# A change to a kernel

A Trainium2 kernel in raw Bass. Each change is traced through the code before it is run; then its result is given, and at the end why.

## The inputs

From the reference program:

~~~python
D_MODEL = 2048
BATCH = 1
SEQ = 256
DEPTH = 1
DEC_BATCH = 8
DEC_SEQ = 4
PAST_LEN = 1024
PAGE_SIZE = 128
D_MIX = D_MODEL
D_SSD = D_MIX // 2
SSD_HEAD_DIM = 64
SSD_HEADS = D_SSD // SSD_HEAD_DIM
SSD_GROUPS = 2
SSD_STATE = 128
SSD_CONV = 4
SSD_CHUNK = 128
CONV_DIM = D_SSD + 2 * SSD_GROUPS * SSD_STATE
D_ATT = D_MIX - D_SSD
ATT_HEAD_DIM = 128
ATT_HEADS = D_ATT // ATT_HEAD_DIM
Q_BLOCK = 128
SB_BIAS_INIT = -7.0
D_FF = 5632
FFN_CONV = 3
IN_DIM = D_SSD + CONV_DIM + SSD_HEADS + 3 * D_ATT
EPS = 1e-6
kernel_name = 'hybrid_ssd_stickbreak_convffn_step'
~~~

The reference program's inputs, by name, type and shape:

~~~text
x_prompt: float32 [1, 256, 2048]
x_sample: float32 [8, 4, 2048]
c_prompt: float32 [1, 2048]
c_sample: float32 [8, 2048]
cache_k: float32 [1, 80, 128, 8, 128]
cache_v: float32 [1, 80, 128, 8, 128]
page_table: int32 [8, 8]
state_ssm: float32 [1, 8, 16, 64, 128]
state_conv: float32 [1, 8, 3, 1536]
state_ffn_conv: float32 [1, 8, 2, 11264]
w_ada: float32 [1, 2048, 12288]
b_ada: float32 [1, 12288]
g_pre_mix: float32 [1, 2048]
g_post_mix: float32 [1, 2048]
g_pre_ffn: float32 [1, 2048]
g_post_ffn: float32 [1, 2048]
w_in: float32 [1, 2048, 5648]
conv_w: float32 [1, 4, 1536]
conv_b: float32 [1, 1536]
dt_bias: float32 [1, 16]
a_log: float32 [1, 16]
d_skip: float32 [1, 16]
g_ssd_norm: float32 [1, 1024]
sb_bias: float32 [1, 8]
w_out: float32 [1, 2048, 2048]
w_ffn_in: float32 [1, 2048, 11264]
ffn_conv_w: float32 [1, 3, 11264]
ffn_conv_b: float32 [1, 11264]
w_ffn_out: float32 [1, 5632, 2048]
~~~

## The kernel

This version passes the check below. Parts that the changes do not touch are left out, as marked.

~~~python
from contextlib import ExitStack
import concourse.bass as bass
from concourse import mybir
F32 = mybir.dt.float32
F32R = mybir.dt.float32r
I32 = mybir.dt.int32
ALU = mybir.AluOpType
ACT = mybir.ActivationFunctionType
ds = bass.ds
P = 128
SSD_CHUNK = 128
KCONV = 4
# ... lines 13 to 43 left out
class Ring:
    def __init__(self, kinds, turns, depths):
# ... lines 46 to 48 left out
        for u, kind in enumerate(kinds):
# ... lines 50 to 58 left out
def hybrid_step(nc, x_prompt, x_sample, c_prompt, c_sample, cache_k, cache_v, page_table, state_ssm, state_conv,
# ... lines 60 to 64 left out
    NB, LS, _ = x_sample.shape
    TS = NB * LS
    T = SEQ + TS
    NT = SEQ // P
    KC = DM // P
    _, _, HS, PD, NS = state_ssm.shape
    DSSD = HS * PD
    SC = DSSD // P
    CD = conv_w.shape[2]
    XC = CD // P
    G = (CD - DSSD) // (2 * NS)
# ... lines 76 to 87 left out
    COL_DT = DSSD + CD
# ... lines 89 to 114 left out
    with ctx:
        BASE = -(-nc.sbuf_base // 32) * 32
        at = lambda name, shape, off, dt=F32: nc.alloc_sbuf_tensor_at(name, shape, dt, offset=BASE + off)
        CH = T * 4
        UNIT = QC * GC * 4
        WREG = RING * UNIT
# ... lines 121 to 140 left out
        later = keep("later", [P, P])
        cmask = keep("cmask", [P, 3 * P])
        sel = keep("sel", [HS, SC, P])
        zbias = keep("zbias", [P, NPG, HA, LS])
        cs = keep("cs", [P, KC * NSEQ + 32])
        small = keep("small", [P, 4 + HA + SC + NSEQ])
        dtb, nega, dskip, eps = (small[0:n, i:i + 1] for i, n in enumerate((HS, HS, HS, P)))
        sbb, dskE = small[:, 4:4 + HA], small[:, 4 + HA:4 + HA + SC]
        fourth = small[:, 4 + HA + SC:]
        incl_s = keep("incl_s", [TS, TS])
        later_s = keep("later_s", [TS, TS])
        before_s = keep("before_s", [TS, TS])
        seq_of = keep("seq_of", [TS, NB])
        gainT = keep("gainT", [P, KC, NSEQ])
        rT = keep("rT", [P, T])
        ptab = keep("ptab", [1, NB * NPG], I32)
        dA_tok = keep("dA_tok", [P, NT + 1, HS])
        dt_tok = keep("dt_tok", [P, NT + 1, HS])
        dend_tok = keep("dend_tok", [P, NT + 2, HS])
        D = cur[0]
        room = nc.sbuf_usable_end - BASE - D
        assert room >= 99840 + CH, room
        rawx, wlox = at("rawx", [P, QC, GC], D + 91648), at("wlox", [P, QC, GC], D + 91648, F32R)
        whi_in = [at(f"whi_in{j}", [P, QC, GC], off, F32R)
                  for j, off in enumerate((D + 18432, D + 26624, DEPTHS[1] * UNIT))]
        hhi = at("hhi", [P, 2, QC, T], D, F32R)
        hlo = at("hlo", [P, 2, QC, T], D + 8 * CH, F32R)
        sq0 = at("sq0", [P, KC, T], D)
        proj = at("proj", [P, PC, T], D + 32 * CH)
        xrow = at("xrow", [P, NT + 1, DM], D + 32 * CH)
        vrow = at("vrow", [P, 6, P], D + 61440)
        crow = at("crow", [NSEQ, DM], D + 64512)
        frow = at("frow", [P, 11, P], D + 72704)
        srow = at("srow", [P, 3, P], D + 78336)
        hf = at("hf", [P, QC, T], D + 91648)
        wdt = at("wdt", [P, KC, HS], D + 87552)
        arow = at("arow", [P, GC], D + 89600)
        dtraw = at("dtraw", [HS, T], D + 99840)
        pages = at("pages", [P, PLACES, HA, DH], D)
        kstage = at("kstage", [P, NT + 1, DATT], 0)
        vtok = at("vtok", [P, NT + 1, DATT], D + 87552)
        kt_a, kt_b = (at(n, [P, 2, HA, P], off) for n, off in (("kt_a", WREG), ("kt_b", 22528)))
        oT = at("oT", [P, AC, T], WREG + 8192)
        pz = [at(f"pz{k}", [P, 3 * P], D + 78336 + 1536 * k) for k in range(2)]
        pa = [at(f"pa{k}", [P, 3 * P], D + 84480 + 1536 * k) for k in range(2)]
        psp = [at(f"psp{k}", [P, 3 * P], D + 33792 + 1536 * k) for k in range(2)]
        pw = [at(f"pw{k}", [P, 3 * P], D + 81408 + 1536 * k) for k in range(2)]
        o_new = at("o_new", [P, HA, TS], WREG + 25088)
        dz, da, dsp = (at(n, [P, NPG, HA, LS], WREG + 26624 + 1024 * i) for i, n in enumerate(("dz", "da", "dsp")))
        dw = at("dw", [P, 2, NPG, HA, LS], WREG + 18432)
        ccol = at("ccol", [P, 3, 27, 4], WREG + 26624)
        cout = at("cout", [27 * 4, 3, P], WREG + 26624 + 1536)
        zrow = at("zrow", [P, 2, P], WREG + 17408)
        later_pages = at("later_pages", [P, NPG, HA, LS], WREG + 21504)
        qmask = at("qmask", [P, HA * (HQ + LS)], WREG + 22528)
        orow = at("orow", [P, 2, P], D + 32768)
        sp_new = at("sp_new", [TS, HA, TS], WREG + 30848)
        xc = at("xc", [P, XC, T], D)
        xraw = at("xraw", [P, XC, T], 0)
        ctmp = at("ctmp", [P, XC, TS], 13824)
        dtT, dA_T, t1, t2, t3 = (at(n, [HS, T], 15360 + CH * i) for i, n in enumerate(("dtT", "dA_T", "t1", "t2", "t3")))
        xdt_tok = at("xdt_tok", [P, NT + 1, DSSD], D + 87552)
        xde_s = at("xde_s", [TS, DSSD], D + 26112)
        B_tok = at("B_tok", [P, NT + 1, G, NS], D + 33792)
        yoff_s = at("yoff_s", [P, SC, TS], D + 32256)
        xde = at("xde", [P, 3, DSSD], D + 46080)
        yT = at("yT", [P, SC, T], D + 59904)
# ... lines 208 to 214 stand in the diff
        steps_s = at("steps_s", [TS, HS, TS], WREG + 4096)
        sco_s = at("sco_s", [TS, HS, TS], WREG + 24576)
        hnew = at("hnew", [P, 2, SC, NS], WREG)
        eaE = at("eaE", [P, SC, P + TS], WREG + 8192)
        cbm = at("cbm", [P, G, T], WREG + 28800)
        dec, sco = ([at(f"{n}{k}", [P, 2, NT, P], off) for k, off in enumerate(o)]
                    for n, o in (("dec", (D + 22016, D + 24064)), ("sco", (WREG + 20224, WREG + 22528))))
        h1T = at("h1T", [P, DSSD], D + 46080)
        acT = at("acT", [HS, T], WREG + 31104)
        bm_s = [at(f"bm_s{k}", [TS, G, NS], D + 30208 + 1024 * k) for k in range(2)]
        ytmp = at("ytmp", [P, SC, P], WREG + 15616)
        rg = at("rg", [P, G, T], D + 55296)
        sq1 = at("sq1", [P, SC, T], D + 46080)
        yhi = at("yhi", [P, SC, T], D, F32R)
        ylo = at("ylo", [P, SC, T], D + SC * CH, F32R)
        mT = at("mT", [P, KC, T], D + 16 * CH)
        sq2 = at("sq2", [P, KC, T], D + 32 * CH)
        h2f = at("h2f", [P, KC, T], D + 48 * CH)
        h2hi = at("h2hi", [P, KC, T], D, F32R)
        h2lo = at("h2lo", [P, KC, T], D + 16 * CH, F32R)
        fT = at("fT", [P, KC, T], D + 32 * CH)
        UP = SEQ + KFFN - 1 + NB * (LS + KFFN - 1)
        ghi = at("ghi", [P, MC, T], D + 55296, F32R)
        glo = at("glo", [P, MC, T], D + 59904, F32R)
        fw = at("fw", [P, 4, 2, MC], D + 64512)
        ug = at("ug", [P, MC, UP], D + 73728)
        uv = at("uv", [P, MC, UP], D + 78624)
        cg = at("cg", [P, MC, UP], D + 83520)
        cv = at("cv", [P, MC, UP], D + 88416)
        pcol = at("pcol", [P, 2 * FC, 2], D + 93312)
        gt = at("gt", [P, MC, T], D + 94016)
        x2tok = at("x2tok", [P, NT + 1, DM], D)
        fcomp = at("fcomp", [P, 11, P], D + 24576)
        FREE = ring.slot[len(ring.slot) - RING - 1]
        fstage = at("fstage", [P, 11, P], FREE * UNIT)
        ghi2 = at("ghi2", [P, MC, T], D + 65856, F32R)
        glo2 = at("glo2", [P, MC, T], D + 30208, F32R)
        fpstage = at("fpstage", [2 * FC, 2, P], D + 35840)
        fsq = at("fsq", [P, 2, T], D + 98624)
        fsum = at("fsum", [P, T], D + 64640)
        rtok = at("rtok", [P, NT + 2], D + 65792)
        gtok = at("gtok", [P, NT + 1, DM - GC], D + 73728)
        gf = at("gf", [P, 4, T], D + 94016)
        ps = ctx.enter_context(nc.psum_tensor("ps", [P, 8, 512], F32))
        def sem(name):
            return ctx.enter_context(nc.semaphore(name))
        raw_full = [sem(f"raw_full{j}") for j in range(DEPTHS[0])]
        hi_ready, lo_ready, w_used = sem("hi_ready"), sem("lo_ready"), sem("w_used")
        pair_full, pair_act, pair_dve = sem("pair_full"), sem("pair_act"), sem("pair_dve")
        ada_row, fold_full, mod_ready = sem("ada_row"), sem("fold_full"), sem("mod_ready")
        in_c, in_vec, in_ctx, in_x, in_misc = (sem(n) for n in ("in_c", "in_vec", "in_ctx", "in_x", "in_misc"))
        consts = sem("consts")
        pool_c, act_c, dve_c = sem("pool_c"), sem("act_c"), sem("dve_c")
        rows_T = sem("rows_T")
        rows_out, ctx_out = sem("rows_out"), sem("ctx_out")
        x_T, x_out = sem("x_T"), sem("x_out")
        c_ready = sem("c_ready")
        sq_ready, sum_ready, root_ready = sem("sq_ready"), sem("sum_ready"), sem("root_ready")
        xr_ready, hp_ready, hs_ready = sem("xr_ready"), sem("hp_ready"), sem("hs_ready")
        h_hi, h_lo = sem("h_hi"), sem("h_lo")
        dt_full, dt_out = sem("dt_full"), sem("dt_out")
        tok_full, ktok_out, vtok_out, tok_dma = sem("tok_full"), sem("ktok_out"), sem("vtok_out"), sem("tok_dma")
        ccol_ready, ccol_T, ccol_out, ccol_dma = sem("ccol_ready"), sem("ccol_T"), sem("ccol_out"), sem("ccol_dma")
        z_full, z_e, z_sp, tail_full, w_e, w_ready, o_full, o_out = (
            sem(n) for n in ("z_full", "z_e", "z_sp", "tail_full", "w_e", "w_ready", "o_full", "o_out"))
        z_na = sem("z_na")
# ... lines 281 to 292 left out
        h0_full = [sem(f"h0_full{j}") for j in range(3)]
        h0T_full, h0T_out, bm_ready, hn_full, hn_out, ys_full = (
            sem(n) for n in ("h0T_full", "h0T_out", "bm_ready", "hn_full", "hn_out", "ys_full"))
# ... lines 296 to 305 left out
        (dt_na, dt_act, dA_full, dA_ready, ac_full, ac_out, ac_exp, eaE_made,
         acE_full, xdt_full, xdt_out, B_full, bh_out, cbm_made, xde_made, yo_full, yo_out,
         z_silu, y_gated, ysq_ready, y_normed, f_add) = (
            sem(n) for n in ("dt_na", "dt_act", "dA_full", "dA_ready", "ac_full", "ac_out",
                             "ac_exp", "eaE_made", "acE_full", "xdt_full", "xdt_out", "B_full",
                             "bh_out", "cbm_made", "xde_made", "yo_full", "yo_out",
# ... lines 312 to 366 left out
            return wlo[:, ring.slot[u]]
        def high_of(g):
            return whi_in[g % HIGH][:] if g < QUARTERS * PROJ_GROUPS else whi[:, (2 * g + 1) % HIGH]
        def keys_of(n):
            return (kt_a, kt_b)[n % 4 // 2][:, n % 2]
        def smp(ap):
            return ap[:, :, SEQ:T].rearrange("p n (b t) -> p n b t", b=NB)
        def up_units(r, s):
            return BEFORE_FFN + RING * (2 * r + s + max(r - 1, 0))
        def down_units(r):
            return up_units(r + 1, 1) + RING if r + 1 < FC // MC else up_units(r, 1) + 2 * RING
        ADDED = 4 * (FC // MC - 1)
        PARTS = (slice(0, 2), slice(2, 4), slice(4, 8), slice(8, 12), slice(12, 16))
        block = ctx.enter_context(nc.Block())
        @block.sync
        def _(sp):
            pos = Place()
            def load(src):
                u = pos.u
                if ring.free[u]:
                    sp.wait_ge(w_used, ring.free[u])
                sp.dma_start(landed_at(u), src).then_inc(raw_full[ring.slot[u]], 16)
                pos.u += 1
            def rows(w, j, col):
                return w[j * QC * P:(j + 1) * QC * P, ds(col, GC)].rearrange("(q p) n -> p q n", p=P)
            def ada():
                group, j = divmod(pos.ada, RING)
                load(rows(w_ada_v, j, ADA_ORDER[group] * GC))
                pos.ada += 1
            for i in range(FIRST):
                ada()
            for kind in MIXER:
                if kind == "a":
                    ada()
                else:
                    q, g = product_of(pos.g)
                    load(rows(w_in_v, q, g * GC if g < ZX_GROUPS else COL_Q + (g - ZX_GROUPS) * GC))
                    pos.g += 1
            sp.wait_ge(w_used, BEFORE_OUT)
            sp.wait_ge(in_misc, 16 * 6)
            for i, (kind, n) in enumerate(PAGE_ORDER):
                place = PAGE_PLACE[i]
                if place in PAGE_PLACE[:i]:
                    old, last = PAGE_ORDER[max(j for j in range(i) if PAGE_PLACE[j] == place)]
                    if old == "k":
                        sp.wait_ge(kT_full, 2 * (last + 1))
                    else:
                        sp.wait_ge(page_summed, last + 1)
                pg = sp.value_load(ptab[0:1, n:n + 1], min_val=0, max_val=NPOOL - 1)
                cache = cache_k if kind == "k" else cache_v
                sp.dma_start(pages[:, place], cache[0][ds(pg, 1)].rearrange("o k h d -> (o k) h d"))\
                    .then_inc(page_full[place], 16)
            sp.wait_ge(page_summed, NPAGES - 2)
            sp.wait_ge(tok_dma, 16 * 6)
            def mixing(kinds):
                for kind in kinds:
                    if kind == "a":
                        ada()
                    else:
                        q, g = product_of(pos.g)
                        load(rows(w_out_v, q, g * GC))
                        pos.g += 1
            for b in range(NB):
                if b == 2:
                    sp.wait_ge(silu_done, 1)
                    sp.wait_ge(dA_full, 1)
                    mixing(OUTPUT[:EARLY])
# ... lines 434 to 439 stand in the diff
            for half in range(2):
                sp.wait_ge(hn_dma[half], 16 * (NB // 2))
            mixing(OUTPUT[EARLY:])
            def fo(r):
                for n in range(RING):
                    load(w_fo_v[r * GC:(r + 1) * GC, n * GC:(n + 1) * GC].rearrange("(q p) n -> p q n", p=P))
            def round_(r, out):
                for s in range(2):
                    for j in range(RING):
                        load(rows(w_fi_v, j, r * GC + s * DFF))
                if out:
                    fo(r - 1)
            for r in range(FC // MC):
                round_(r, r > 0)
            fo(FC // MC - 1)
            for n in range(2 * NT + 2):
                t, late = divmod(n, 2)
                cols = slice(DM - GC, DM) if late else slice(0, DM - GC)
                sp.wait_ge(y_ready, n + 1)
                if t < NT:
                    sp.dma_start(y_prompt[0, t * P:(t + 1) * P, cols], x2tok[:, t, cols]).then_inc(y_dma, 16)
                else:
                    sp.dma_start(y_sample.rearrange("b t d -> (b t) d")[:, cols], x2tok[0:TS, t, cols]).then_inc(y_dma, 16)
            sp.wait_ge(y_dma, 16 * (2 * NT + 2))
        @block.gpsimd
        def _(pool):
            c = Count(pool, pool_c)
            ge, fill = ALU.is_ge, 0.0
            pool.memset(cs[:], 0.0).then_inc(consts, 1)
            for m, v in ((ident, 0.0), (fourth, 0.0), (ones, 1.0), (incl, 1.0), (later, 1.0), (cmask, 1.0), (sel, 1.0), (incl_s, 1.0),
                         (later_s, 1.0), (before_s, 1.0), (seq_of, 1.0)):
                c.mark(pool.memset(m[:], v))
            c.settle()
            def keep_where(m, pattern, base, cm):
                c.mark(pool.affine_select(out=m, in_=m, compare_op=ge, fill=fill, base=base, pattern=pattern,
                                          channel_multiplier=cm))
            c.mark(pool.affine_select(out=ident[:], in_=ident[:], compare_op=ALU.not_equal, fill=1.0, base=0,
                                      pattern=[[-1, P]], channel_multiplier=1))
            def place(first):
                c.mark(pool.affine_select(out=fourth[:], in_=fourth[:], compare_op=ALU.not_equal, fill=1.0, base=-first,
                                          pattern=[[-1, NSEQ]], channel_multiplier=1))
            place(0)
            keep_where(incl[:], [[1, P]], 0, -1)
            keep_where(later[:], [[-1, P]], -1, 1)
            keep_where(cmask[:, 0:P], [[1, P]], -1, -1)
            keep_where(cmask[:, 2 * P:3 * P], [[1, P]], -1, -1)
            keep_where(sel[:], [[P, SC], [1, P]], 0, -PD)
            keep_where(incl_s[:], [[1, TS]], 0, -1)
            keep_where(later_s[:], [[-1, TS]], -1, 1)
            keep_where(before_s[:], [[1, TS]], -1, -1)
            keep_where(seq_of[:], [[-LS, NB]], 0, 1)
            c.settle()
            keep_where(sel[:], [[-P, SC], [-1, P]], PD - 1, PD)
            place(32)
            keep_where(incl_s[:], [[-LS, NB], [0, LS]], 0, 1)
            keep_where(later_s[:], [[-LS, NB], [0, LS]], 0, 1)
            keep_where(before_s[:], [[-LS, NB], [0, LS]], 0, 1)
            keep_where(seq_of[:], [[LS, NB]], LS - 1, -1)
            c.settle()
            place(64)
            keep_where(incl_s[:], [[LS, NB], [0, LS]], LS - 1, -1)
            keep_where(later_s[:], [[LS, NB], [0, LS]], LS - 1, -1)
            keep_where(before_s[:], [[LS, NB], [0, LS]], LS - 1, -1)
            c.settle()
            place(96)
            c.settle()
            c.link(pool.memset(eps[:], EPS))
# ... lines 507 to 544 left out
            pool.wait_ge(yo_out, 2)
            pool.dma_start(ssm_prompt[0, 0].rearrange("(c a) d n -> (a d) c n", a=P // PD), hnew[:, 1]).then_inc(ssm_dma, 16)
            for b in range(NB):
                pool.wait_ge(hn_out, b + 1)
                pool.dma_start(ssm_sample[0, b].rearrange("(c a) d n -> (a d) c n", a=P // PD), hnew[:, b % 2])\
# ... lines 550 to 588 left out
        def _(pe):
# ... lines 590 to 670 left out
            def sums(sq, chunks, bank):
                for n, k in enumerate(chunks):
# ... lines 673 to 773 left out
            def tail(k):
                pe.wait_ge(z_sp, k + 1)
                o, sp = ps[:, 6], psp[k % 2]
# ... lines 777 to 779 left out
                else:
                    mm(o[:, 0:3 * P], later[:], sp[:], start=True, stop=True)
                    i = mm(o[:, P:2 * P], ones[:], sp[:, 2 * P:3 * P], start=False, stop=True, skip_group_check=True)
# ... lines 783 to 942 left out
                if n == NPAGES + 8:
                    b_rows()
            pe.wait_ge(xdt_out, 3)
            pe.wait_ge(cbm_made, 1)
            def first_state():
                pe.wait_ge(bh_out, 1)
                pe.wait_ge(xde_made, 1)
                for g in range(G):
                    i = mm(ps[:, 6 + g, :], B_tok[:, 0, g, :], xde[:, 0, g * GCH * P:(g + 1) * GCH * P], start=True, stop=True)
                i.then_inc(yo_full, 1)
            def decays_of(bank, chunks):
                pe.wait_ge(bh_out, 2)
                for c in chunks:
                    i = mm(ps[:, bank, (c % 3) * (P + TS):(c % 3 + 1) * (P + TS)], sel[:, c, :], acT[:, P:T], start=True, stop=True)
                i.then_inc(acE_full, 1)
            def decay_sums(c):
                pe.wait_ge(steps_ready, c + 1 + (c >= 2))
                if c >= 2:
                    pe.wait_ge(dec_ready, c - 1 + (c >= 4))
                mm(ps[:, 4 * (c % 2), :], later[:], steps[c % 2][:].rearrange("p a t i -> p (a t i)"),
                   start=True, stop=True).then_inc(seg_full, 1)
            def sample_sums():
                pe.wait_ge(steps_ready, 3)
                mm(ps[0:TS, 1, :], later_s[:], steps_s[:].rearrange("p h i -> p (h i)"), start=True, stop=True)\
                    .then_inc(seg_full, 1)
            def y_diag(c):
                pe.wait_ge(sco_ready, c + 1 + (c >= 4))
                if c >= 2:
                    pe.wait_ge(yd_out, c - 1)
                for t in range(NT):
                    for a in range(2):
                        h = 2 * c + a
                        i = mm(ps[a * PD:(a + 1) * PD, 2 + c % 2, t * P:(t + 1) * P], xdt_tok[:, t, h * PD:(h + 1) * PD],
                               sco[c % 2][:, a, t, :], start=True, stop=True)
                i.then_inc(yd_full, 1)
            def y_samples():
                pe.wait_ge(sco_ready, 5)
                for c in range(SC):
                    for a in range(2):
                        h = 2 * c + a
                        i = mm(ps[a * PD:(a + 1) * PD, 1, c * TS:(c + 1) * TS], xdt_tok[0:TS, NT, h * PD:(h + 1) * PD],
                               sco_s[:, h, :], start=True, stop=True)
                i.then_inc(yd_full, 1)
            decay_sums(0)
            decay_sums(1)
            sample_sums()
            first_state()
            for c in range(SC):
                if c + 2 < SC:
                    decay_sums(c + 2)
                y_diag(c)
                if c == 1:
                    decays_of(6, range(0, 3))
                    decays_of(7, range(3, 6))
                if c == 3:
                    pe.wait_ge(eaE_made, 1)
                    decays_of(6, range(6, SC))
            y_samples()
            pe.wait_ge(eaE_made, 3)
            for c in range(SC):
                i = mm(ps[:, 4 + c // 4, (c % 4) * P:(c % 4 + 1) * P], h1T[:, c * P:(c + 1) * P],
                       xc[:, SC + G + c // GCH, P:2 * P], start=True, stop=True)
            i.then_inc(yo_full, 1)
            for c in range(SC):
                o = ps[:, 6 + c // 4, (c % 4) * P:(c % 4 + 1) * P]
                mm(o, xde[:, 1, c * P:(c + 1) * P], B_tok[:, 0, c // GCH, :], start=True, stop=False)
# ... lines 1009 to 1015 stand in the diff
                    pe.wait_ge(h0T_out, b)
# ... lines 1017 to 1033 stand in the diff
                           start=(b == 0), stop=(b == NB - 1), skip_group_check=True)
                i.then_inc(ys_full, 1)
            pe.wait_ge(ysrow_out, 1)
            for c in range(SC):
                g = c // GCH
                i = mm(ps[:, g, (c % GCH) * TS:(c % GCH + 1) * TS], ysrow[g * TS:(g + 1) * TS, (c % GCH) * P:(c % GCH + 1) * P],
                       ident[g * TS:(g + 1) * TS, g * TS:(g + 1) * TS], start=True, stop=True)
            i.then_inc(ys_T_full, 1)
            pe.wait_ge(hn_out, NB)
            pe.wait_ge(ov_lo, 2)
            for kind in OUTPUT:
                if kind == "a":
                    if pos.ada == FIRST + MIXER.count("a"):
                        pe.wait_ge(root_ready, 1 + G)
                    ada()
                else:
                    n = pos.g - QUARTERS * PROJ_GROUPS
                    if n == 2 * OUT_GROUPS:
                        pe.wait_ge(y_lo, 1)
                    product(lambda k: (yhi[:, k, :], ylo[:, k, :]) if k < SC else (ohi[:, k - SC, :], olo[:, k - SC, :]))
                    if n == 0:
                        pe.wait_ge(ysq_ready, 1)
                        for g in range(G):
                            sums(sq1, range(g * GCH, (g + 1) * GCH), 6 + g)
            fold()
            pe.wait_ge(pair_dve, ALL_DVE)
            norm_sums(sq2)
            norm_sums(sq2)
            def by_rows(bank0, xs, first, last):
                u, g = pos.u, pos.g
                low, high = low_of(u), high_of(g)
                pe.wait_ge(lo_ready, g + 1)
                for q in range(QC):
                    if q % 2 == 0:
                        pe.wait_ge(h_lo, 4 + q // 2 + 1)
                    xh, xl = xs(q)
                    for m in range(MC):
                        o, cols = ps[:, bank0 + m, 0:T], slice(m * P, (m + 1) * P)
                        mm(o, high[:, q, cols], xh, start=(q == 0), stop=False)
                        mm(o, high[:, q, cols], xl, start=False, stop=False)
                        i = mm(o, low[:, q, cols], xh, start=False, stop=False)
                i.then_inc(w_used, 1)
                pos.u += 1
                pos.g += 1
            def up(r, s):
                out0 = r if isinstance(r, int) else 2
                if out0 >= 2:
                    pe.wait_ge(f_add, 4 * r - 5 + s)
                elif r == 1:
                    pe.wait_ge(f_u, s + 1)
                for j in range(RING):
                    if r + s == 0 and j:
                        pe.wait_ge(h_lo, 4 + j + 2)
                    (by_rows if r + s + j == 0 else unit3)(4 * s, lambda q: (h2hi[:, j * QC + q, :], h2lo[:, j * QC + q, :]), j == 0, j == RING - 1)
            def down(r, last=False):
                pe.wait_ge(f_lo, r + 1)
                for n in range(4):
                    if n < 2:
                        if last:
                            pe.wait_ge(f_add, 4 * r - 1 + n)
                        else:
                            pe.wait_ge(f_u, 2 * r + 3 + n)
                    else:
                        pe.wait_ge(f_add, 4 * r + n - 1)
                    unit3(4 * (n % 2), lambda q: (ghi[:, q, :], glo[:, q, :]), True, True)
            ROUNDS = FC // MC
            up(0, 0)
# ... lines 1101 to 1171 left out
        def _(act):
# ... lines 1173 to 1201 left out
            def modulate(f, hi_, shift, part):
                n, p = modulated[0] + 1, part.start // QC
                act.wait_ge(xr_ready, n)
                for j, k in enumerate(range(part.start, part.stop)):
# ... lines 1206 to 1319 left out
            for n in range(LAST_SLOT):
# ... lines 1321 to 1351 left out
                if n == NPAGES + 8:
                    act.wait_ge(B_full, 2)
                    fn(B_tok[:, 0:2], ps[:, 6, :].rearrange("p (t g n) -> p t g n", t=2, g=G), ACT.Copy)
                    fn(B_tok[0:TS, 2], ps[0:TS, 7, 0:G * NS].rearrange("p (g n) -> p g n", g=G), ACT.Copy).then_inc(bh_out, 1)
# ... lines 1356 to 1363 left out
            for k in range(SC):
# ... lines 1365 to 1368 left out
                if k == 1:
                    act.wait_ge(seg_full, 3)
                    fn(sco_s[:].rearrange("p h i -> p (h i)"), ps[0:TS, 1, :], ACT.Exp).then_inc(dec_ready, 1)
                    act.wait_ge(yo_full, 1)
# ... lines 1373 to 1380 left out
            for b in range(NB):
                act.wait_ge(h0T_full, b + 1)
                if b >= 2:
                    act.wait_ge(ys_full, b - 1)
                fn(h0T[b % 2][:].rearrange("p (b x) -> p b x", b=2), ps[:, 0:2, :], ACT.Copy).then_inc(h0T_out, 1)
                if b in (1, 3):
                    act.wait_ge(yo_out, 1)
# ... lines 1388 to 1430 left out
            for p, chunks in enumerate(PARTS):
# ... lines 1432 to 1517 left out
        def _(dve):
            pos = Place()
            c = Count(dve, dve_c)
            tt, ts, stt, cp = dve.tensor_tensor, dve.tensor_scalar, dve.scalar_tensor_tensor, dve.tensor_copy
            MUL, ADD, SUB, MIN, MAX = ALU.mult, ALU.add, ALU.subtract, ALU.min, ALU.max
            dve.wait_ge(consts, 3)
            def vectors():
                dve.wait_ge(rows_T, 2)
                cp(vecT[:, 0, :], ps[:, 2, 0:P])
                cp(vecT[:, 1, 0:V_GS + SC], ps[:, 2, P:P + V_GS + SC]).then_inc(rows_out, 1)
            def contexts():
# ... lines 1529 to 1531 left out
                cp(rows[:, 8:11], ps[:, 1, 0:3 * P].rearrange("p (c r g) -> p c r g", c=3, g=8))
                for g in range(4):
                    cp(xpad[:, 3 * g:3 * g + 3, :, 0:KCONV - 1],
                       ps[:, 3, 0:288].rearrange("p (c b k g) -> p g c b k", c=3, b=NB, g=4)[:, g])
                cp(vecT[:, 2:6, 0:2 * FC], ps[:, 4, :].rearrange("p (v k) -> p v k", v=4)[:, :, 0:2 * FC]).then_inc(rows_out, 1)
# ... lines 1537 to 1542 left out
            def rows_of():
                pos.ada += 1
                dve.wait_ge(w_used, ring.ada[RING * pos.ada - 1] + 1)
                cp(arow[:], ps[:, 7, :]).then_inc(ada_row, 1)
# ... lines 1547 to 1582 left out
            def prepare(f, src, scale, shift, g, lo_, hi_, before):
# ... lines 1584 to 1594 left out
                for p, part in enumerate(PARTS):
# ... lines 1596 to 1616 left out
            def dt_part():
                dve.wait_ge(dt_full, dts[0] + 1)
                if dts[0] == 0:
                    cp(dtraw[:], ps[0:HS, 6, 0:T]).then_inc(dt_out, 1)
# ... lines 1621 to 1626 left out
            cp(xT[:, :, SEQ:T], ps[:, 0, :].rearrange("p (k w) -> p k w", k=KC)).then_inc(rows_out, 1)
            for g in range(4):
                dve.wait_ge(x_T, 6 + g)
                cp(xT[:, 4 * g:4 * g + 4, P:2 * P], ps[:, (5 + g) % 8, :].rearrange("p (m w) -> p m w", m=4)).then_inc(rows_out, 1)
            dve.wait_ge(sum_ready, 1)
            cp(rT[:], ps[:, 5, 0:T]).then_inc(rows_out, 1)
# ... lines 1633 to 1653 left out
            def conv_rows():
                dve.wait_ge(in_misc, 16 * 6)
                cp(zbias[:], sbb[:].unsqueeze(1).unsqueeze(3).to_broadcast([P, NPG, HA, LS]))
                dve.wait_ge(pair_dve, BY_DVE)
                dve.wait_ge(w_used, ring.gemm[QUARTERS * PROJ_GROUPS - 1] + 1)
                for g in range(4):
                    chunks = slice(XP + 3 * g, XP + 3 * g + 3)
                    cp(ccol[:, :, 0:3, g], proj[:, chunks, SEQ - 3:SEQ])
                    i = cp(ccol[:, :, 3:27, g].rearrange("p c (b k) -> p c b k", b=NB), smp(proj)[:, chunks, :, LS - 3:LS])
                i.then_inc(ccol_ready, 1)
                c.mark(cp(xpad[:, :, :, KCONV - 1:], smp(proj)[:, XP:XP + XC]))
# ... lines 1665 to 1681 left out
            for t in range(NT + 1):
# ... lines 1683 to 1685 left out
                cp(vtok[0:w, t, :].rearrange("p (b x) -> p b x", b=2), ps[0:w, 2 * (n % 4):2 * (n % 4) + 2, :])\
# ... lines 1687 to 1693 left out
            def z_of(k):
# ... lines 1695 to 1699 left out
                if k == 0:
                    c.link(ts(z, ps[0:TS, 6, 0:HT], SCALE, None, MUL))
                    c.link(tt(h_t(z), h_t(z), sbb[0:TS].unsqueeze(2).to_broadcast([TS, HA, TS]), ADD))
                else:
                    c.link(ts(z, ps[:, 6, 0:3 * P], SCALE, sbb[:, h:h + 1], MUL, ADD))
                stt(a, z, -1.0, z, MUL, MIN).then_inc(z_na, 1)
            def softplus(k):
                z, sp = extent(pz[k % 2], k), extent(psp[k % 2], k)
                dve.wait_ge(z_e, k + 1)
                c.link(stt(sp, z, 0.0, extent(pa[k % 2], k), MAX, ADD))
                c.link(tt(z, z, sp, SUB))
                if k == 0:
                    tt(sp_new[:], h_t(sp), mask_s, MUL).then_inc(z_sp, 1)
                else:
                    tt(edges(sp), edges(sp), edges(cmask[:]), MUL).then_inc(z_sp, 1)
# ... lines 1715 to 1725 left out
            def k_half(n):
# ... lines 1727 to 1729 left out
                cp(keys_of(n)[:, 4:8, :], ps[:, keys_bank(n, 1), :].rearrange("p (h x) -> p h x", h=4)).then_inc(kT_dve, 1)
# ... lines 1731 to 1733 left out
            def dt_raw():
                c.link(ts(t1[:], dtraw[:], dtb[:], None, ADD))
                stt(t2[:], t1[:], -1.0, t1[:], MUL, MIN).then_inc(dt_na, 1)
            def dt_soft(part):
                if part == 0:
                    dve.wait_ge(dt_act, 1)
                    c.link(ts(nega[:], nega[:], -1.0, None, MUL))
                    dve.wait_ge(dt_act, 3)
                    c.link(ts(t3[:], t2[:], 1.0, None, ADD))
                    c.link(ts(t3[:], t3[:], 1.0, None, SUB))
                    c.link(ts(dA_T[:], t3[:], 0.0, None, ALU.is_equal))
# ... lines 1745 to 1753 left out
                ts(dA_T[:], dtT[:], nega[:], None, MUL).then_inc(dt_na, 1)
            def conv_prompt_part(xs):
                for x in xs:
                    i = ts(xraw[:, x, 0:SEQ], proj[:, XP + x, 0:SEQ], cw(KCONV - 1, x), vecT[:, 1, V_CB + x:V_CB + x + 1], MUL, ADD)
# ... lines 1758 to 1784 left out
            def softplus_pages(b):
# ... lines 1786 to 1788 left out
                for d, src, dst in ((1, dsp, later_pages), (2, later_pages, da)):
                    c.mark(tt(dst[:, 0:NPG - d], src[:, 0:NPG - d], src[:, d:], ADD))
                    c.link(cp(dst[:, NPG - d:], src[:, NPG - d:]))
                tt(later_pages[:, 0:4], da[:, 0:4], da[:, 4:], ADD).then_inc(dn_suffix, 1)
                cp(later_pages[:, 4:], da[:, 4:]).then_inc(dn_suffix, 1)
# ... lines 1794 to 1835 left out
            dve.memset(ps[:, 4, 0:2 * P], 0.0)
            for n in range(LAST_SLOT):
                if n < NPAGES and not keys_by_act(n):
                    k_half(n)
                if n % NPG == 6 and 22 <= n:
                    summed((n - 22) // NPG)
                if head_at(n, 5) is not None:
                    masked(head_at(n, 5))
                if head_at(n, 2) is not None:
                    softplus(head_at(n, 2))
                if n == 9:
                    dve.wait_ge(ccol_dma, 32)
                if n % NPG == 1 and 9 <= n < NPAGES + 9:
                    scored((n - 9) // NPG)
                if n % NPG == 2 and 10 <= n < NPAGES + 10:
                    softplus_pages((n - 10) // NPG)
                if n % NPG == 4 and 12 <= n < NPAGES + 12:
                    log_weights((n - 12) // NPG)
                mixer_part(n)
                if n == 4:
                    dt_raw()
                if n in (8, 11, 13):
                    dt_soft((8, 11, 13).index(n))
                if head_at(n, 0) is not None:
                    z_of(head_at(n, 0))
                if head_at(n, 3) is not None:
                    logs_of(head_at(n, 3))
                if n == NPAGES + 3:
                    dve.wait_ge(ac_full, 1)
                    c.mark(cp(dskE[:], ps[:, 6, 0:SC]))
                if n == NPAGES + 3:
                    dve.wait_ge(dA_full, 1)
                    for rows, at_ in ((dA_tok, 0), (dt_tok, P)):
                        cp(rows[:, 0:NT, :].rearrange("p t h -> p (t h)"), ps[:, 2, at_:at_ + NT * HS])
                        i = cp(rows[0:TS, NT, :], ps[0:TS, 2, at_ + NT * HS:at_ + (NT + 1) * HS])
                    i.then_inc(dA_ready, 1)
                if n == NPAGES + 5:
                    dve.wait_ge(ac_full, 2)
                    cp(acT[:], ps[0:HS, 2, 192:192 + T]).then_inc(ac_out, 1)
                if n == NPAGES + 6:
                    state_inputs()
            dve.wait_ge(ov_hi, 2)
            tt(olo[:, :, SEQ:T], oT[:, :, SEQ:T], ohi[:, :, SEQ:T].bitcast(F32), SUB).then_inc(ov_lo, 1)
            tt(heads(xde_s[:]), heads(xdt_tok[0:TS, NT]), dend_tok[0:TS, 3, :].unsqueeze(2).to_broadcast([TS, HS, PD]), MUL)\
                .then_inc(xde_made, 1)
            def weigh(k):
                dve.wait_ge(dec_ready, k + 1 + (k >= 2))
                if k >= 2:
                    dve.wait_ge(yd_full, k - 1)
                pair = lambda a: a.rearrange("p a t i -> p a (t i)")
                tt(pair(sco[k % 2][:]), pair(dec[k % 2][:]), cbm[:, k // GCH, 0:SEQ].unsqueeze(1).to_broadcast([P, 2, SEQ]), MUL)\
                    .then_inc(sco_ready, 1)
            def weigh_samples():
                dve.wait_ge(dec_ready, 3)
                groups = sco_s[:].rearrange("p (g h) i -> p g h i", g=G)
                tt(groups, groups, cbm[0:TS, :, SEQ:T].unsqueeze(2).to_broadcast([TS, G, HS // G, TS]), MUL).then_inc(sco_ready, 1)
            def diag_out(k):
                dve.wait_ge(yd_full, k + 1)
                stt(yT[:, k, 0:SEQ], xc[:, k, 0:SEQ], dskE[:, k:k + 1], ps[:, 2 + k % 2, 0:SEQ], MUL, ADD).then_inc(yd_out, 1)
            dve.wait_ge(cbm_made, 1)
            for k in range(SC):
                weigh(k)
                if k + 2 < SC:
                    steps_of(k + 2)
                if k:
                    diag_out(k - 1)
                if k == 3:
# ... lines 1903 to 1909 stand in the diff
            dve.wait_ge(yd_out, SC + 1)
            dve.wait_ge(yo_full, 2)
# ... lines 1912 to 1929 stand in the diff
                if b == 1:
                    dve.wait_ge(ssm_dma, 16)
                if b >= 2:
                    dve.wait_ge(hn_dma[b % 2], 16 * (b // 2))
                for k in range(SC):
                    last_token = P + b * LS + LS - 1
                    i = stt(hnew[:, b % 2, k, :], h0[:, b % 3, k, :], eaE[:, k, last_token:last_token + 1],
                            ps[:, 2 + 4 * (b % 2) + k // 4, (k % 4) * P:(k % 4 + 1) * P], MUL, ADD)
                i.then_inc(hn_out, 1)
                if b in (2, 4):
                    lo()
            dve.wait_ge(ys_T_full, 1)
            c.link(tt(yoff_s[:].rearrange("p (g c) x -> p g c x", g=G), eaE[:, :, P:P + TS].rearrange("p (g c) x -> p g c x", g=G), ps[:, 0:G, 0:GCH * TS].rearrange("p g (c x) -> p g c x", c=GCH), MUL))
            c.link(tt(yT[:, :, SEQ:T], yT[:, :, SEQ:T], yoff_s[:], ADD))
            dve.wait_ge(z_silu, 1)
            tt(yT[:], yT[:], proj[:, ZP:ZP + SC, :], MUL).then_inc(y_gated, 1)
            dve.wait_ge(y_gated, 1)
            for g in range(G):
                i = normed(yT[:, g * GCH:(g + 1) * GCH], yT[:, g * GCH:(g + 1) * GCH], rg[:, g], GCH)
            i.then_inc(y_normed, 1)
            def branch_samples(p):
                part = slice(4 * p, 4 * p + 4)
                dve.wait_ge(g1_ready, 1)
                dve.wait_ge(sq_ready, 4 + p + 1)
                c.mark(tt(smp(mT)[:, part], smp(mT)[:, part], per_seq(gainT)[:, part], MUL))
            def sums_of_rows(n):
                dve.wait_ge(sum_ready, n)
                cp(rT[:], ps[:, 5, 0:T]).then_inc(rows_out, 1)
            def low_y():
                dve.wait_ge(y_normed, 1)
                dve.wait_ge(y_hi, 1)
                for k in range(SC):
                    i = stt(ylo[:, k, :], yT[:, k, :], vecT[:, 1, V_GS + k:V_GS + k + 1], yhi[:, k, :].bitcast(F32), MUL, SUB)
                i.then_inc(y_lo, 1)
            n, a = QUARTERS * PROJ_GROUPS, FIRST + MIXER.count("a")
            for kind in OUTPUT:
                if kind == "a":
                    ada(a)
                    a += 1
                else:
                    q, g = product_of(n)
                    if n == QUARTERS * PROJ_GROUPS + 2 * OUT_GROUPS:
                        gain(G1, V_POST_MIX, 0.0).then_inc(g1_ready, 1)
                    if q != 2:
                        for i in range(2):
                            from_psum(mT[:, MC * g + 2 * i:MC * g + 2 * i + 2, :], n, i)
                    if pos.g < QUARTERS * (PROJ_GROUPS + OUT_GROUPS):
                        lo()
                    if q == 1 and g:
                        branch_samples(g - 1)
                    if n == QUARTERS * PROJ_GROUPS + 1:
                        low_y()
                    n += 1
            mod_of()
            dve.wait_ge(mod_ready, 24)
            branch_samples(3)
            sums_of_rows(5)
            norms[0] += 1
            dve.wait_ge(root_ready, norms[0])
            c.link(dve.reciprocal(rT[:], rT[:]))
            dve.wait_ge(m_gained, 4)
            for p in range(4):
                part = slice(4 * p, 4 * p + 4)
                c.link(tt(mT[:, part], mT[:, part], rT[:].unsqueeze(1).to_broadcast([P, 4, T]), MUL))
                tt(xT[:, part], xT[:, part], mT[:, part], ADD).then_inc(x2_ready, 1)
            dve.wait_ge(x2_ready, 4)
            prepare(h2f, xT, SC2, SH2, V_PRE_FFN, h2lo, h2hi, 4)
            dve.wait_ge(g2, 1)
            def taps_of(r):
                cols = vecT[:, 2:6, 0:2 * FC].rearrange("p v (s k) -> p v s k", s=2)[:, :, :, ds(r * MC, MC)]
                c.link(cp(fw[:], cols))
            def conv(r, s):
# ... lines 2002 to 2005 left out
                for k in range(MC):
                    i = ts(o[:, k, 0:W], u[:, k, 2:UP], fw[:, 3, s, k:k + 1], fw[:, 0, s, k:k + 1], MUL, ADD)
# ... lines 2008 to 2074 left out
            def total(k):
                dve.wait_ge(sq_ready, 12 + k + 1)
                if k == 0:
                    cp(fsum[:], fsq[:, 0, :]).then_inc(tile_summed, 1)
# ... lines 2079 to 2081 left out
            def rows_of_gf(g):
                dve.wait_ge(gf_T, 4 * g + 4)
                cp(gtok[:, 0, g * GC:(g + 1) * GC], ps[:, 5, :]).then_inc(gf_out, 1)
                cp(gtok[0:TS, 2, g * GC:(g + 1) * GC], ps[0:TS, 7, :]).then_inc(gf_out, 1)
# ... lines 2086 to 2113 left out
def kernel(**inputs):
# ... lines 2115 to 2124 left out
    for i, shape in enumerate(_OUTS):
# ... lines 2126 to 2129 left out
~~~

## The check

Each version is built for the chip and then run in the instruction-level simulator with its race detector on. The run must end, and the outputs must be finite and agree with the reference within bounds. A version can fail by a data race, a semaphore race, a deadlock, NaN or inf, wrong values, a read of memory that it has not written, or a refusal by the build. The simulator fills memory that was never written with NaN and refuses most reads of bytes that still belong to an earlier tile.

## Change 1, to the kernel above

~~~diff
--- before.py
+++ after.py
@@ -208,7 +208,7 @@
         ohi = at("ohi", [P, AC, T], D + 69120, F32R)
         olo = at("olo", [P, AC, T], D + 78336, F32R)
         h0 = at("h0", [P, 3, SC, NS], D + 13824)
-        h0T = [at(f"h0T{k}", [P, DSSD], off) for k, off in enumerate((D + 91648, D + 87552))]
+        h0T = [at(f"h0T{k}", [P, DSSD], off) for k, off in enumerate((D + 50176, D + 87552))]
         c_own = at("c_own", [P, NB, G, TS], WREG + 13312)
         ysrow = at("ysrow", [G * TS, DSSD // G], D + 55296)
         steps = [at(f"steps{k}", [P, 2, NT, P], WREG + 2048 * k) for k in range(2)]
@@ -434,6 +434,7 @@
                 if b == 2:
                     sp.wait_ge(yd_full, SC + 1)
                 if b >= 3:
+                    sp.wait_ge(h0T_full, b - 2)
                     sp.wait_ge(hn_out, b - 2)
                 sp.dma_start(h0[:, b % 3], state_ssm[0, b].rearrange("(c a) d n -> (a d) c n", a=P // PD))\
                     .then_inc(h0_full[b % 3], 16)
@@ -1009,7 +1010,6 @@
                 i = mm(o, xde[:, 2, c * P:(c + 1) * P], B_tok[:, 1, c // GCH, :], start=False, stop=True)
             i.then_inc(yo_full, 1)
             pe.wait_ge(yd_out, SC + 1)
-            pe.wait_ge(yo_out, 2)
             def state_T(b):
                 pe.wait_ge(h0_full[b % 3], 16 * (b // 3 + 1))
                 if b:
@@ -1017,17 +1017,24 @@
                 for c in range(SC):
                     i = tr(ps[:, c // 4, (c % 4) * P:(c % 4 + 1) * P], h0[:, b % 3, c, :], P)
                 i.then_inc(h0T_full, 1)
-            state_T(0)
-            for b in range(NB):
-                pe.wait_ge(bm_ready, b + 2)
+            def new_state(b):
+                pe.wait_ge(bm_ready, b + 1 + (b >= 2))
+                if b == 1:
+                    pe.wait_ge(yo_out, 2)
                 if b >= 2:
                     pe.wait_ge(hn_out, b - 1)
                 for c in range(SC):
                     i = mm(ps[:, 2 + 4 * (b % 2) + c // 4, (c % 4) * P:(c % 4 + 1) * P], xde_s[:, c * P:(c + 1) * P],
                            bm_s[b % 2][:, c // GCH, :], start=True, stop=True)
                 i.then_inc(hn_full, 1)
+            new_state(0)
+            for b in range(NB):
+                if b == 0:
+                    pe.wait_ge(yo_out, 1)
+                state_T(b)
                 if b + 1 < NB:
-                    state_T(b + 1)
+                    new_state(b + 1)
+                pe.wait_ge(bm_ready, 3)
                 pe.wait_ge(h0T_out, b + 1)
                 for g in range(G):
                     i = mm(ps[32 * g:32 * g + TS, 4 + g, :], c_own[:, b, g, :], h0T[b % 2][:, g * GCH * P:(g + 1) * GCH * P],
@@ -1903,7 +1910,12 @@
                     weigh_samples()
                 if k == 4:
                     c.mark(tt(yT[:, :, SEQ:T], xc[:, 0:SC, SEQ:T], dskE[:].unsqueeze(2).to_broadcast([P, SC, TS]), MUL))
+            def mask_b(b):
+                ts(bm_s[b % 2][:].rearrange("p g n -> p (g n)"), B_tok[0:TS, NT].rearrange("p g n -> p (g n)"),
+                   seq_of[:, b:b + 1], None, MUL).then_inc(bm_ready, 1)
             diag_out(SC - 1)
+            mask_b(0)
+            mask_b(1)
             dve.wait_ge(yd_full, SC + 1)
             c.settle()
             tt(yT[:, :, SEQ:T], yT[:, :, SEQ:T], ps[:, 1, 0:SC * TS].rearrange("p (c x) -> p c x", c=SC), ADD).then_inc(yd_out, 1)
@@ -1912,18 +1924,14 @@
             dve.wait_ge(eaE_made, 3)
             c.link(tt(ytmp[:], eaE[:, :, 0:P], ps[:, 4:6, :].rearrange("p b (c x) -> p (b c) x", c=4), MUL))
             tt(yT[:, :, P:2 * P], yT[:, :, P:2 * P], ytmp[:], ADD).then_inc(yo_out, 1)
-            dve.wait_ge(yo_full, 3)
-            cp(hnew[:, 1].rearrange("p (b c) n -> p b (c n)", b=2), ps[:, 6:8, :]).then_inc(yo_out, 1)
             c.link(dve.memset(c_own[:], 0.0))
             for b in range(NB):
                 i = cp(c_own[:, b, :, b * LS:(b + 1) * LS], xc[:, SC + G:SC + 2 * G, SEQ + b * LS:SEQ + (b + 1) * LS])
             i.then_inc(bm_ready, 1)
-            def mask_b(b):
-                ts(bm_s[b % 2][:].rearrange("p g n -> p (g n)"), B_tok[0:TS, NT].rearrange("p g n -> p (g n)"),
-                   seq_of[:, b:b + 1], None, MUL).then_inc(bm_ready, 1)
-            mask_b(0)
-            mask_b(1)
+            dve.wait_ge(yo_full, 3)
+            cp(hnew[:, 1].rearrange("p (b c) n -> p b (c n)", b=2), ps[:, 6:8, :]).then_inc(yo_out, 1)
             for b in range(NB):
+                dve.wait_ge(h0_full[b % 3], 16 * (b // 3 + 1))
                 dve.wait_ge(hn_full, b + 1)
                 if b + 2 < NB:
                     mask_b(b + 2)
~~~

### Trace

1. The hunks in order.
- `h0T[0]` moves from D+91648 to D+50176.
- SP adds `h0T_full >= b-2` before reloading `h0[b%3]`.
- PE drops the up-front `yo_out >= 2`.
- PE gains `new_state(b)`, issued before `state_T(b)`: banks 2,3 for even b, 6,7 for odd b. Its waits are `bm_ready >= b+1+(b>=2)`, `yo_out >= 2` at b=1, and `hn_out`. The loop waits `yo_out >= 1` at b=0 and `bm_ready >= 3`.
- DVE moves `mask_b(0)`, `mask_b(1)` to just after `diag_out(SC-1)`.
- DVE puts `c_own` before the `hnew[:, 1]` copy and adds a wait on `h0_full`.

2. Sizes: T=288, CH=1152, SC=8, DSSD=1024, TS=32. `h0T[0]` takes 4096 bytes, D+50176 to D+54272. `xde` is D+46080 to D+58368 in rows of 4096, so `xde[:,1]` has exactly these bytes. `h1T` ends at D+50176, `ysrow` starts at D+55296, `yT` at D+59904. The z chunks of `proj` are read later by the gating. `proj` starts at D+36864, and its `XC` chunks plus the z chunks make 20 chunks, ending at D+59904. If z takes the first 8, it ends at D+46080; the definition of `ZP` is left out, but `xde` itself already lies over chunks 8 and up, so the new address adds no overlap beyond the one that `xde` has.

3. Can ACT write `h0T[0]` while PE still reads `xde[:,1]`? The readers are `mm(o, xde[:, 1, ...], B_tok[:, 0, ...])`, before the third `yo_full` increment. ACT writes after `h0T_full >= 1`, which the last transpose of `state_T(0)` raises on completion. That transpose comes later on PE, and the Trainium skill's TensorE page says that matmuls start and complete in program order, with only LDWEIGHTS pulled ahead. An earlier matmul has therefore read its weights. Closed by that increment.

4. Later tenant of those bytes: `sq1`, D+46080 to D+55296. Its squares are of the gated y. `y_gated` follows `ys_T_full`, which PE raises after all eight products with `h0T`. The last read of `h0T[0]` is at b=6. Closed. `sq2` comes later still.

5. `h0` reload. At b=3 SP overwrites slot 0, which `state_T(0)` reads on PE and the `stt` of trip 0 reads on DVE. In the new order `hn_out >= 1` no longer implies `state_T(0)` is done, since `new_state(0)` comes before it. `sp.wait_ge(h0T_full, b - 2)` gives 1 at b=3, exactly `state_T(0)`; at b=7 it is 5, `state_T(4)`, slot 1. The DVE side is held by `hn_out >= b-2`. Both readers are covered.

6. Does DVE see the loaded `h0`? `hn_full` alone would no longer say so. The new wait asks 16, 16, 16, 32, 32, 32, 48, 48 for b=0..7. Could the next load's increments meet this wait early? Load b+3 needs `hn_out >= b+1`, after the DVE wait, and `h0T_full >= b+1`, after the PE wait. There is only one load in flight per semaphore, as the skill's DMA page requires. Closed.

7. `bm_ready` counts. Increments: mask 0 is 1, mask 1 is 2, `c_own` is 3, mask 2 is 4, up to mask 7 at 9. `new_state` waits 1, 2, 4, 5, 6, 7, 8, 9. The product with `c_own` waits 3. All agree. `mask_b(b+2)` rewrites `bm_s[b%2]` after `hn_full >= b+1`, when `new_state(b)` has finished.

8. Early `mask_b` reads `B_tok[0:TS, NT]`, written by ACT under `bh_out` 1. Does DVE have an order with it? `diag_out(7)` waited `yd_full >= 8`; PE passed `pe.wait_ge(bh_out, 1)` in `first_state` before `y_diag(0)`. So the order goes ACT, PE, DVE. `seq_of` is a constant set up behind `consts`. Its start partition is 0, as is that of `B_tok`, so the operands are legal.

9. Early writes to `bm_s`, D+30208 to D+32256. `xde_s` ends at D+30208 and `yoff_s` starts at D+32256; `dec` and `h0` end at D+26112. A last page place, if it reaches here, is read by PE in the attention part, before `y_diag`, so `yd_full >= 8` covers it. `whi_in[1]` covers these bytes, but `high_of` uses it only for the input projection. Closed.

10. `xde_s` for `new_state(0)`: DVE writes it before `weigh(0)`, and `bm_ready` 1 comes from a later DVE instruction. DVE is strict FIFO, and between them DVE itself waits on products that depend on its later `sco_ready`; the write cannot still be pending. Closed.

11. PSUM. `new_state(0)` writes banks 2,3. The `y_diag` results there are read by `diag_out`, all before `yd_out` reaches 9, which PE waits. Meanwhile DVE may read 4,5 for `ytmp` and 6,7 for `hnew`: different banks. `state_T(0)` writes 0,1: bank 1's sample sums were read before `yd_out` 9, and bank 0's last use, `decay_sums(6)`, was read by ACT before `sco_ready` allowed `y_diag(6)`. `new_state(1)` writes 6,7 only after `yo_out >= 2`, the copy of those banks. The `ys` products go to 4,5 after `yo_out >= 1`, which follows the `ytmp` read through `c.link`. `new_state(2)` goes to 2,3 with `hn_out >= 1`, trip 0's read. `state_T(b)` waits `h0T_out >= b`.

12. Accumulation bits. The `ys` sum opens at b=0 in banks 4,5 and stays open eight trips. `new_state` starts in 2,3,6,7 and the transposes in 0,1. The PSUM page limits a clear to the output's bank and quadrants, so nothing clears the open sum.

13. `c_own`, WREG+13312 to WREG+15360, is now written before the `yo_full >= 3` wait. `eaE` ends at its start; `ytmp` begins at WREG+15616. `oT` lies underneath (WREG+8192 to WREG+17408), but DVE waited `ov_hi >= 2` and made its own `olo` from it long before. The memset is still linked before its copies. `hnew[:,1]` lies over `steps_s`, already consumed when `seg_full` was raised.

14. Deadlock by hand. PE: `yd_out` 9, `bm_ready` 1, `new_state(0)`, `yo_out` 1 (DVE needs only `yo_full` 2), `state_T(0)`, `bm_ready` 2, `yo_out` 2 (DVE needs `yo_full` 3, already raised), `new_state(1)`, `bm_ready` 3, `h0T_out` 1, product 0. DVE trip 0 needs `h0_full[0]` and `hn_full` 1, both present. PE trip 1: `state_T(1)`, then `bm_ready` 4 and `hn_out` 1 from DVE trip 0. DVE trip 1 needs `ssm_dma` 16, which pool issues after `yo_out` 2. Middle: PE trip 3 needs `h0_full[0]` 32; SP needs `h0T_full` 1 and `hn_out` 1, past. `new_state(4)` needs `hn_out` 3 and `bm_ready` 6, from DVE trip 2. ACT at b=3 needs `h0T_full` 4, given by `state_T(3)` before `new_state(4)`, so DVE's `lo()` at b=4 cannot close a loop through it. Last: trip 7 issues `state_T(7)` and no new state; `h0T_out` 8 follows `ys_full` 6. ACT's weight work at b=1 and 3 is left out, but its printed waits ask no more than `yo_out` 1. No cycle appears.

15. Weighing. No fault was found. The riskiest new access is ACT's write of `h0T[0]` over `xde[:,1]`, closed by `i.then_inc(h0T_full, 1)` after the state products on PE; next is the `h0` reload, closed by `sp.wait_ge(h0T_full, b - 2)`. The remaining doubt lies in the omitted ACT lines. The forecast is a pass.

Verdict before the run: it passes the check (chance of passing: 90 in 100).

### Result

The version passed the check.

## Why change 1 passed

A near version failed with a data race:

~~~text
RaceCondition: Single-core race (core 0)
WRITE(rawx_77) without proper synchronization with prior op READ(h0T0_138) which is PE instruction #4599, but this WRITE is only synchronized with PE instructions through #4598. The current op is SDMA packets on HWDGE queue of SP (qSPDynamicHW) engines 0,1,2,3,4,5,6,7,8,9,10,11,12,13,14,15 (#261 on engine 0).
Prior Instruction I-8503 :  PE Matmult wait:S[h0T_out]>=7 out=[dt.float32@ps_set+2048:[[4096, 32], [1, 512]]] in=[dt.float32@h0T0_138_set:[[1024, 128], [1, 512]], dt.float32@c_own_140_set+384:[[512, 128], [1, 32]]] start_tensor_calc=False stop_tensor_calc=False tile_size=(128, 32) tile_position=(0, 0) 
[cut]
~~~

From that version to this one:

~~~diff
--- before.py
+++ after.py
@@ -209,5 +209,5 @@
         olo = at("olo", [P, AC, T], D + 78336, F32R)
         h0 = at("h0", [P, 3, SC, NS], D + 13824)
-        h0T = [at(f"h0T{k}", [P, DSSD], off) for k, off in enumerate((D + 91648, D + 87552))]
+        h0T = [at(f"h0T{k}", [P, DSSD], off) for k, off in enumerate((D + 50176, D + 87552))]
         c_own = at("c_own", [P, NB, G, TS], WREG + 13312)
         ysrow = at("ysrow", [G * TS, DSSD // G], D + 55296)
~~~

The easiest place to break is the lifetime of `h0T[0]`. `rawx` starts at `D + 91648`, the old address of `h0T[0]`, and SP's later weight loads can land there.

SP starts `mixing(OUTPUT[EARLY:])` after `sp.wait_ge(hn_dma[half], 16 * (NB // 2))`. That proves that `hn_out` reached 8, so `new_state(7)` ended. In the kernel before the change, the state matmuls of b=7 came after the b=6 product with `h0T[0]` on PE, so this wait covered the product too. Now `new_state(b + 1)` stands before product b, and state 7 no longer implies product 6.

The near version kept the old address, and its message names exactly this pair. The write is `rawx_77`; the read is `h0T0_138` by the matmul waiting `h0T_out` >= 7, with `c_own` offset 384 = 6·64 (b=6, g=0). Ordering reaches PE #4598, likely the last matmul of `new_state(7)`, and the read is #4599.

The `D + 50176` line removes the overlap. The new bytes are exactly `xde[:, 1]`, whose PE readers precede the `h0T_full` increment. The next printed tenant, `sq1`, follows `y_gated`, which follows `ys_T_full`. The rule that overlapping accesses need an order comes from the message and the check; PE's matmul completion order comes from the Trainium skill.

The trace in hindsight. The forecast was right. Steps 3 and 4 decided it: they close the new address against `xde[:, 1]` before it and `sq1` after it. The trace is incomplete, though: it never mentions `rawx`, nor that moving the new state ahead of product b takes away the order between product 6 and SP's later loads, which is why the address had to move. Step 15 rightly ranks the `h0T[0]` write first, but only for its earlier tenant. Step 2 rested on the left-out `ZP`, and step 14 on left-out ACT and pool lines; the pass settles those doubts for the simulator only. The chip was not run.

To carry over. When matmuls are moved ahead of a consumer on PE, recheck every later wait, including a DMA queue's, that used their completion as proof that the consumer had finished with a buffer sharing bytes with a landing area.
